# HGRN phase: token-major v and gate projections at 512 output columns, with weights streamed as two K halves and PSUM banks redistributed

A Trainium2 kernel in Tile, reviewed for correctness before it was run.

## The reference

~~~python
import math
import jax, jax.numpy as jnp
from jax import lax
import numpy as np
D_MODEL = 1024
BATCH = 1
SEQ = 2048
DEPTH = 1
DEC_BATCH = 8
DEC_SEQ = 16
PAST_LEN = 256
CHUNK = 64
MIX_WIDTH = D_MODEL
HG_WIDTH = MIX_WIDTH // 2
HG_HEAD_DIM = 128
HG_HEADS = HG_WIDTH // HG_HEAD_DIM
ATT_WIDTH = MIX_WIDTH - HG_WIDTH
ATT_HEAD_DIM = 64
ATT_HEADS = ATT_WIDTH // ATT_HEAD_DIM
LEFT_CHUNKS = 8
ATT_REACH = LEFT_CHUNKS * CHUNK
BAND = ATT_REACH + CHUNK
REL_CLIP = 128
N_REL = 2 * REL_CLIP + 1
D_FF = 4 * D_MODEL
IN_WIDTH = 4 * HG_WIDTH + 3 * ATT_WIDTH
SPLITS = [HG_WIDTH, 2 * HG_WIDTH, 3 * HG_WIDTH, 4 * HG_WIDTH,
          4 * HG_WIDTH + ATT_WIDTH, 4 * HG_WIDTH + 2 * ATT_WIDTH]
EPS = 1e-6
NEG = -1e30
kernel_name = 'hymba_hgrn2_chunkband_stream_step'
def rmsnorm(x, g):
    xf = x.astype(jnp.float32)
    y = xf * lax.rsqrt(jnp.mean(xf * xf, axis=-1, keepdims=True) + EPS)
    return (y * g.astype(jnp.float32)).astype(x.dtype)
def hgrn2_scan(q, k, v, logf, s0):
    B, T, H, DK = q.shape
    C = min(CHUNK, T)
    N = T // C
    def to_chunks(a):
        return a.reshape(B, N, C, H, a.shape[-1]).transpose(1, 0, 3, 2, 4)
    qc, kc, vc, gc = to_chunks(q), to_chunks(k), to_chunks(v), to_chunks(logf)
    causal = jnp.tril(jnp.ones((C, C), dtype=bool))[:, :, None]
    def step(S, inp):
        qb, kb, vb, gb = inp
        b = jnp.cumsum(gb, axis=2)
        inter = jnp.einsum('bhtk,bhkv->bhtv', qb * jnp.exp(b), S)
        diff = b[:, :, :, None, :] - b[:, :, None, :, :]
        decay = jnp.where(causal, jnp.exp(jnp.minimum(diff, 0.0)), 0.0)
        scores = jnp.einsum('bhtsk,bhsk->bhts', qb[:, :, :, None, :] * decay, kb)
        intra = jnp.einsum('bhts,bhsv->bhtv', scores, vb)
        b_last = b[:, :, -1:, :]
        S_new = (jnp.exp(b_last[:, :, 0, :])[..., None] * S
                 + jnp.einsum('bhsk,bhsv->bhkv', kb * jnp.exp(b_last - b), vb))
        return S_new, inter + intra
    S_fin, o = lax.scan(step, s0, (qc, kc, vc, gc))
    o = o.transpose(1, 0, 3, 2, 4).reshape(B, T, H, v.shape[-1])
    return o, S_fin
def band_attention(q, k, v, qpos, kpos, kvalid, rel_bias):
    rel = jnp.clip(kpos[None, :] - qpos[:, None], -REL_CLIP, REL_CLIP) + REL_CLIP
    bias = rel_bias.astype(jnp.float32)[:, rel]
    s = jnp.einsum('bqhd,bkhd->bhqk', q, k, preferred_element_type=jnp.float32)
    s = s * (1.0 / math.sqrt(ATT_HEAD_DIM)) + bias[None]
    s = jnp.where(kvalid[None, None, None, :], s, NEG)
    p = jax.nn.softmax(s, axis=-1)
    return jnp.einsum('bhqk,bkhd->bqhd', p.astype(v.dtype), v)
def prompt_attention(q, k, v, rel_bias):
    B, T, H, Dh = q.shape
    N = T // CHUNK
    pad = ((0, 0), (ATT_REACH, 0), (0, 0), (0, 0))
    kp = jnp.pad(k, pad)
    vp = jnp.pad(v, pad)
    qc = q.reshape(B, N, CHUNK, H, Dh).transpose(1, 0, 2, 3, 4)
    key_off = jnp.arange(BAND) - ATT_REACH
    q_off = jnp.arange(CHUNK)
    def one_chunk(args):
        c, qb = args
        start = c * CHUNK
        kb = lax.dynamic_slice_in_dim(kp, start, BAND, axis=1)
        vb = lax.dynamic_slice_in_dim(vp, start, BAND, axis=1)
        kpos = start + key_off
        return band_attention(qb, kb, vb, start + q_off, kpos, kpos >= 0, rel_bias)
    o = lax.map(one_chunk, (jnp.arange(N), qc))
    return o.transpose(1, 0, 2, 3, 4).reshape(B, T, H, Dh)
def trunk_layer(x, s0, k_past, v_past, lb, norm1_g, w_in, hg_norm_g, rel_bias,
                att_norm_g, w_out, norm2_g, w_up, w_down):
    B, T, _ = x.shape
    f32 = jnp.float32
    h = rmsnorm(x, norm1_g)
    proj = h @ w_in
    hq, hf, hi, hg, aq, ak, av = jnp.split(proj, SPLITS, axis=-1)
    fgate = lb + (1.0 - lb) * jax.nn.sigmoid(hf.astype(f32))
    logf = jnp.log(fgate)
    kk = 1.0 - fgate
    hd = lambda a: a.reshape(B, T, HG_HEADS, HG_HEAD_DIM)
    if s0 is None:
        s0 = jnp.zeros((B, HG_HEADS, HG_HEAD_DIM, HG_HEAD_DIM), f32)
    o_h, s_new = hgrn2_scan(hd(hq.astype(f32)), hd(kk), hd(hi.astype(f32)), hd(logf), s0.astype(f32))
    o_h = rmsnorm(o_h, hg_norm_g.reshape(HG_HEADS, HG_HEAD_DIM)).reshape(B, T, HG_WIDTH)
    o_h = (o_h * jax.nn.silu(hg.astype(f32))).astype(x.dtype)
    ad = lambda a: a.reshape(B, T, ATT_HEADS, ATT_HEAD_DIM)
    q, k, v = ad(aq), ad(ak), ad(av)
    if k_past is None:
        o_a = prompt_attention(q, k, v, rel_bias)
        keep = min(ATT_REACH, T)
        k_rows, v_rows = k[:, T - keep:], v[:, T - keep:]
    else:
        W = k_past.shape[1]
        k_all = jnp.concatenate([k_past.astype(k.dtype), k], axis=1)
        v_all = jnp.concatenate([v_past.astype(v.dtype), v], axis=1)
        kpos = jnp.arange(W + T) - W
        o_a = band_attention(q, k_all, v_all, jnp.arange(T), kpos,
                             jnp.ones((W + T,), dtype=bool), rel_bias)
        k_rows, v_rows = k, v
    o_a = rmsnorm(o_a.reshape(B, T, ATT_WIDTH), att_norm_g)
    x = x + jnp.concatenate([o_h, o_a.astype(x.dtype)], axis=-1) @ w_out
    u = rmsnorm(x, norm2_g) @ w_up
    x = x + jnp.square(jax.nn.relu(u)) @ w_down
    return x, s_new, k_rows, v_rows
def setup_inputs(seed: int = 0) -> dict:
    key = jax.random.key(seed)
    ks = jax.random.split(key, 16)
    n = lambda k, shape, s: (jax.random.normal(k, shape, jnp.float32) * s)
    att_cache_len = min(ATT_REACH, PAST_LEN)
    return {
        'x_prompt': n(ks[0], (BATCH, SEQ, D_MODEL), 1.0),
        'x_sample': n(ks[1], (DEC_BATCH, DEC_SEQ, D_MODEL), 1.0),
        'state_hgrn': n(ks[2], (DEPTH, DEC_BATCH, HG_HEADS, HG_HEAD_DIM, HG_HEAD_DIM), 0.5),
        'cache_k': n(ks[3], (DEPTH, DEC_BATCH, att_cache_len, ATT_HEADS, ATT_HEAD_DIM), 1.0),
        'cache_v': n(ks[4], (DEPTH, DEC_BATCH, att_cache_len, ATT_HEADS, ATT_HEAD_DIM), 1.0),
        'lb_param': n(ks[5], (DEPTH, HG_WIDTH), 0.5),
        'norm1_g': 1.0 + n(ks[6], (DEPTH, D_MODEL), 0.1),
        'w_in': n(ks[7], (DEPTH, D_MODEL, IN_WIDTH), D_MODEL ** -0.5),
        'hg_norm_g': 1.0 + n(ks[8], (DEPTH, HG_WIDTH), 0.1),
        'rel_bias': n(ks[9], (DEPTH, ATT_HEADS, N_REL), 0.5),
        'att_norm_g': 1.0 + n(ks[10], (DEPTH, ATT_WIDTH), 0.1),
        'w_out': n(ks[11], (DEPTH, MIX_WIDTH, D_MODEL), MIX_WIDTH ** -0.5),
        'norm2_g': 1.0 + n(ks[12], (DEPTH, D_MODEL), 0.1),
        'w_up': n(ks[13], (DEPTH, D_MODEL, D_FF), D_MODEL ** -0.5),
        'w_down': n(ks[14], (DEPTH, D_FF, D_MODEL), 0.5 * D_FF ** -0.5),
        'final_norm_g': 1.0 + n(ks[15], (D_MODEL,), 0.1),
    }
def reference(x_prompt, x_sample, state_hgrn, cache_k, cache_v, lb_param, norm1_g, w_in,
              hg_norm_g, rel_bias, att_norm_g, w_out, norm2_g, w_up, w_down, final_norm_g):
    sm = jax.nn.softmax(lb_param.astype(jnp.float32), axis=0)
    lbs = jnp.cumsum(sm, axis=0) - sm[0:1]
    xp, xs = x_prompt, x_sample
    sp_l, kp_l, vp_l, ss_l, ks_l, vs_l = [], [], [], [], [], []
    for l in range(DEPTH):
        lw = (lbs[l], norm1_g[l], w_in[l], hg_norm_g[l], rel_bias[l], att_norm_g[l],
              w_out[l], norm2_g[l], w_up[l], w_down[l])
        xp, sp, kp, vp = trunk_layer(xp, None, None, None, *lw)
        xs, ss, ksm, vsm = trunk_layer(xs, state_hgrn[l], cache_k[l], cache_v[l], *lw)
        sp_l.append(sp); kp_l.append(kp); vp_l.append(vp)
        ss_l.append(ss); ks_l.append(ksm); vs_l.append(vsm)
    y_prompt = rmsnorm(xp, final_norm_g)
    y_sample = rmsnorm(xs, final_norm_g)
    new_state_hgrn_prompt = jnp.stack(sp_l)
    new_cache_k_prompt = jnp.stack(kp_l)
    new_cache_v_prompt = jnp.stack(vp_l)
    new_state_hgrn_sample = jnp.stack(ss_l)
    new_cache_k_sample = jnp.stack(ks_l)
    new_cache_v_sample = jnp.stack(vs_l)
    return (y_prompt, y_sample, new_state_hgrn_prompt, new_cache_k_prompt, new_cache_v_prompt,
            new_state_hgrn_sample, new_cache_k_sample, new_cache_v_sample)
_drawn_inputs = setup_inputs
def setup_inputs(seed=0):
    import zlib
    import numpy as np
    out = dict(_drawn_inputs(seed))
    spreads = {}
    factors = {}
    for name, (base, spread) in spreads.items():
        noise = np.random.default_rng([zlib.crc32(name.encode()), seed]).standard_normal(out[name].shape)
        drawn = base * np.exp(spread * noise) if base else spread * noise
        out[name] = __import__('jax').numpy.asarray(drawn.astype(out[name].dtype))
    for name, factor in factors.items():
        out[name] = (out[name] * factor).astype(out[name].dtype)
    return out
~~~

## The kernel before

This version passed the check below.

Parts that the change does not touch are left out, as marked.

~~~python
from contextlib import ExitStack
import concourse.bass as bass
import concourse.tile as tile
from concourse import mybir
from concourse.masks import make_identity
from concourse._compat import with_exitstack
F32 = mybir.dt.float32
F32R = mybir.dt.float32r
BF16 = mybir.dt.bfloat16
U8 = mybir.dt.uint8
AF = mybir.ActivationFunctionType
ALU = mybir.AluOpType
PSUM = bass.MemoryType.PSUM
DRAM = bass.MemoryType.DRAM
P = 128
D = 1024
KT = D // P
NPT = 16
NTT = 17
HGH = 4
AH = 8
DFF = 4096
EPS = 1e-6
BIG = 1e30
WC = 256
GROUPS = [[0, 1, 16], [2, 3, 4], [5, 6, 7], [8, 9, 10], [11, 12, 13], [14, 15]]
GROUPS_M = [list(range(0, 6)), list(range(6, 12)), list(range(12, 17))]
TODO = [("p", 0), ("p", 1)]
# ... lines 29 to 31 left out
NV = 10
HN = KT * P * max(len(x) for x in GROUPS_M)
# ... lines 34 to 40 left out
def consts(c, pool):
    nc = c.nc
    c.ident = pool.tile([P, P], F32, name="ident")
    make_identity(nc, c.ident)
    c.ones = pool.tile([P, P], F32, name="ones")
    nc.gpsimd.memset(c.ones, 1.0)
    c.r1 = pool.tile([P, NTT], F32, name="r1")
    c.mhalf = pool.tile([P, 8], F32, name="mhalf")
    nc.gpsimd.memset(c.mhalf, -0.5)
def gain_tile(c, pool, name, a):
    n = a.shape[-1]
    t = pool.tile([P, n], F32, name=name)
    c.nc.sync.dma_start(out=t, in_=a.broadcast_to([P, n]))
    return t
def gain_rows(c, t, a, ps_pool, tag):
# ... lines 56 to 58 left out
    def spread():
        for o in range(0, n, 512):
            ps = ps_pool.tile([P, 512], F32, tag=tag, name="grow_ps")
# ... lines 62 to 64 left out
def rsq(c, ss, n, width, key="", r=None):
    nc = c.nc
    if r is None:
        r = c.small.tile([P, 8], F32, tag="r" + key, name="r", bufs=4)
# ... lines 69 to 72 left out
def sumsq(c, x, n, key=""):
    nc = c.nc
    junk = c.junk.tile([P, n], BF16, tag="junk" + key.replace("y", ""), name="junk")
    ss = c.small.tile([P, 1], F32, tag="ss" + key, name="ss", bufs=4)
# ... lines 77 to 80 left out
def transpose_split(c, src, hi, lo, col, nk=KT):
    nc = c.nc
    for k0 in range(0, nk, 4):
        ps = c.ps_tx.tile([P, 4, P], F32, tag=c.ps_tx_tag, name="tx")
# ... lines 85 to 122 left out
class HT:
    def __init__(self, c, tiles):
        self.c, self.tiles, self.next, self.ld = c, tiles, 0, []
        self.hi, self.lo = c.hT
    def ready(self):
        return True
    def pre(self, n=1):
        while n and len(self.ld) < len(self.tiles) and self.ready():
            self.ld.append(self.load(self.tiles[len(self.ld)]))
            n -= 1
    def add(self):
        j = self.next
        if j == len(self.tiles) or not self.ready():
            return
        self.next += 1
        self.pre(j + 1 - len(self.ld))
        self.put(self.ld[j], slice(j * P, (j + 1) * P))
        self.pre()
    def load(self, t):
        c, nc = self.c, self.c.nc
        xT = c.xin.tile([P, D], F32, tag="x", name="xT")
        nc.sync.dma_start(out=xT, in_=c.xT[t])
        xT = xT.rearrange("p (k t) -> p k t", k=KT)
        nc.gpsimd.tensor_tensor(out=xT, in0=xT, in1=c.g1[:, :, None].broadcast_to([P, KT, P]), op=ALU.mult)
        rb = c.small.tile([P, P], F32, tag="rb", name="rb", bufs=3)
        nc.scalar.activation(rb, c.ones, AF.Copy, scale=c.r1[:, t:t + 1])
        return xT, rb
    def put(self, x, col):
        c, nc = self.c, self.c.nc
        xT, rb = x
        ps = c.ps_tx.tile([P, 4, P], F32, tag=c.ps_tx_tag, name="rT")[:, 0, :]
        nc.tensor.matmul(ps, rb, c.ident, start=True, stop=True)
        nc.vector.tensor_tensor(out=xT, in0=xT, in1=ps[:, None, :].broadcast_to([P, KT, P]), op=ALU.mult)
        h = self.hi[:, :, col]
        nc.scalar.copy(h, xT)
        nc.vector.tensor_tensor(out=self.lo[:, :, col], in0=xT, in1=h.bitcast(F32), op=ALU.subtract)
class RawHT(HT):
    def load(self, t):
        c = self.c
        xT = c.xin.tile([P, D], F32, tag="x", name="xT")
        c.nc.sync.dma_start(out=xT, in_=c.xT[t])
        return xT.rearrange("p (k t) -> p k t", k=KT)
    def put(self, xT, col):
        c, nc = self.c, self.c.nc
        for k in (slice(0, 4), slice(4, 8)):
            x = xT[:, k, :]
            nc.vector.tensor_tensor(out=x, in0=x, in1=c.g1[:, k, None].broadcast_to([P, 4, P]), op=ALU.mult)
            h = self.hi[:, k, col]
            nc.scalar.copy(h, x)
            nc.vector.tensor_tensor(out=self.lo[:, k, col], in0=x, in1=h.bitcast(F32), op=ALU.subtract)
    def put_next(self):
        j = self.next
        self.next += 1
        self.put(self.ld[j], slice(j * P, (j + 1) * P))
    def scale_rows(self, out):
        c, nc = self.c, self.c.nc
        n = len(self.tiles)
        ps = c.ps_tx.tile([P, 4, P], F32, tag=c.ps_tx_tag, name="rT")
        for j, t in enumerate(self.tiles):
            rb = c.small.tile([P, P], F32, tag="rb", name="rb", bufs=3)
            nc.scalar.activation(rb, c.ones, AF.Copy, scale=c.r1[:, t:t + 1])
            nc.tensor.matmul(ps[:, j, :], rb, c.ident, start=True, stop=True)
        self.rows = out
        nc.scalar.copy(out.rearrange("p (a b) -> p a b", b=P), ps[:, :n, :])
def token_scale(c, t, x):
    rsq(c, sumsq(c, x, D), 1, D, r=c.r1[:, t:t + 1])
def token_scales(c, tiles):
    x = None
    for t in list(tiles) + [None]:
        if x is not None:
            token_scale(c, last, x)
        if t is not None:
            last, x = t, c.xst.tile([P, D], F32, tag="x", name="x")
            c.nc.scalar.dma_start(out=x, in_=rows(c, c.x_prompt, c.x_sample, t))
        yield
class OT(HT):
    def __init__(self, c, tiles, ready=lambda: True):
        super().__init__(c, tiles)
        self.ready = ready
    def load(self, t):
        c = self.c
        og = c.xin.tile([P, D], F32, tag="x", name="og")
        c.nc.sync.dma_start(out=og, in_=c.og[t * P:(t + 1) * P, :])
        return og
    def put(self, og, col):
        transpose_split(self.c, og, self.hi, self.lo, col.start)
def wpools(c, s, bufs, raws, xs):
    c.xin = s.enter_context(c.tc.tile_pool(reuse_waits="tile", name="xin", bufs=xs))
    c.junk = s.enter_context(c.tc.tile_pool(reuse_waits="tile", name="junk", bufs=1))
    c.wraw = s.enter_context(c.tc.tile_pool(reuse_waits="tile", name="wraw", bufs=raws))
    c.wsp = s.enter_context(c.tc.tile_pool(reuse_waits="tile", name="wsp", bufs=bufs))
RAW, PIECE = 1024, 512
class W:
    def __init__(self, c, w, ncol=WC, pool=None):
        nc = c.nc
        self.p = []
        self.kp = kp = PIECE // ncol
        for r0 in range(0, w.shape[1], RAW):
            raw = c.wraw.tile([P, RAW], F32, tag="wraw", name="wraw")
            nc.sync.dma_start(out=raw, in_=w[:, r0:r0 + RAW])
            for o in range(0, RAW, PIECE):
                rw = raw[:, o:o + PIECE]
                hi = (pool or c.wsp).tile([P, PIECE], F32R, tag="whi", name="whi")
                lo = (pool or c.wsp).tile([P, PIECE], F32R, tag="wlo", name="wlo")
                nc.scalar.copy(hi, rw)
                nc.vector.tensor_tensor(out=lo, in0=rw, in1=hi.bitcast(F32), op=ALU.subtract)
                self.p.append(tuple(x.rearrange("p (k c) -> p k c", k=kp) for x in (hi, lo)))
    def hi(self, k, s):
        return self.p[k // self.kp][0][:, k % self.kp, s]
    def lo(self, k, s):
        return self.p[k // self.kp][1][:, k % self.kp, s]
def wseq(c):
    srcs = [(c.w_in[i], WC) for _ in GROUPS for i in (4, 2, 3, 0, 1, 5, 6, 7)]
    for kind, _ in TODO:
        srcs += [(c.w_in[i], WC) for i in (12, 8, 9, 10, 11, 13)] if kind == "p" else \
            [(c.w_out[i], WC) for i in range(D // WC)]
    for _ in GROUPS_M:
        for fc in range(DFF // WC):
            srcs += [(c.w_up[fc], WC), (c.w_down[fc, 0], 512), (c.w_down[fc, 1], 512)]
    w = W(c, *srcs[0])
    yield None
    for x in srcs[1:]:
        nxt = W(c, *x)
        yield w
        w = nxt
    yield w
def mm3(c, ps, pairs, parts=1):
    nc = c.nc
    n = len(pairs)
    for i, (lh, ll, rh, rl) in enumerate(pairs):
        nc.tensor.matmul(ps, lh, rh, start=(i == 0), stop=False)
        nc.tensor.matmul(ps, lh, rl, start=False, stop=False)
        nc.tensor.matmul(ps, ll, rh, start=False, stop=(i == n - 1))
        if (i + 1) % (n // parts) == 0 and i + 1 < n:
            yield
PARTS = 2
Y1, Y2 = 1.7, 1.7
def proj_fm(c, w, hT, n, parts=PARTS):
    hi, lo = hT.hi, hT.lo
    for f in range(WC // P):
        fs = slice(f * P, (f + 1) * P)
        for c0, cn in splits(n):
            ps = c.ps_mm.tile([P, 512], F32, tag="mm", name="mm")[:, :cn]
            cs = slice(c0, c0 + cn)
            for _ in mm3(c, ps, [(w.hi(k, fs), w.lo(k, fs), hi[:, k, cs], lo[:, k, cs]) for k in range(KT)], parts):
                yield f, cs, None
            yield f, cs, ps
def proj_tm(c, w, hT, js, parts=PARTS):
    hi, lo = hT.hi, hT.lo
    full = slice(0, WC)
    for j in js:
        ts = slice(j * P, (j + 1) * P)
        ps = c.ps_mm.tile([P, 512], F32, tag="mm", name="mm")[:, :WC]
        for _ in mm3(c, ps, [(hi[:, k, ts], lo[:, k, ts], w.hi(k, full), w.lo(k, full)) for k in range(KT)], parts):
            yield j, None
        yield j, ps
def fm_cost(cs):
    return 0.01 * (cs.stop - cs.start) / PARTS
TM_COST = 2.6 / PARTS
def lower_bound(c, pool):
    nc = c.nc
    a = pool.tile([P, 4], F32, name="lb_a")
    e = pool.tile([P, 4], F32, name="lb_e")
    c.lb = pool.tile([P, 4], F32, name="lb")
    c.lb1 = pool.tile([P, 4], F32, name="lb1")
    row = c.small.tile([P, P], F32, tag="rb", name="rb", bufs=3)[0:4, :]
    nc.sync.dma_start(out=row, in_=c.lb_param.rearrange("o (h p) -> (o h) p", p=P))
    ps = c.ps_tx.tile([P, 4, P], F32, tag=c.ps_tx_tag, name="lbT")[:, 0, :4]
    nc.tensor.transpose(ps, row, c.ident[0:4, 0:4])
    nc.vector.tensor_copy(a, ps)
    mx = pool.tile([P, 4], F32, name="lb_m")
    nc.vector.tensor_copy(mx, a)
    nc.vector.tensor_tensor(out=a, in0=a, in1=mx, op=ALU.subtract)
    nc.scalar.activation(e, a, AF.Exp)
    nc.vector.reciprocal(a, e)
    nc.vector.tensor_tensor(out=e, in0=e, in1=a, op=ALU.mult)
    nc.vector.tensor_tensor(out=c.lb, in0=e, in1=e, op=ALU.subtract)
    nc.vector.tensor_scalar(out=c.lb1, in0=c.lb, scalar1=-1.0, scalar2=1.0, op0=ALU.mult, op1=ALU.add)
def hgrn_proj(c, gs, start):
    nc = c.nc
    hT = start
    GMAX = max(len(x) for x in GROUPS) * P
    flat = c.qf
    b = c.h0p.tile([P, HN], F32, tag="h_lo", name="bias")
    c.bias = b[:, :AH * 640].rearrange("p (h k) -> p h k", h=AH)
    c.oa = b[:, AH * 640:AH * 640 + D]
    for gi, g in enumerate(gs):
        tiles = GROUPS[gi]
        n = len(tiles) * P
        nxt = None
        g.v = [c.hv.tile([P, 512], F32, tag="v", name="v") for _ in tiles]
        def r1(j):
            return c.r1[:, tiles[j]:tiles[j] + 1]
        def tok(w, dst, ch, sig, done, pre=None):
            for j in range(len(tiles)):
                if pre:
                    pre()
                for _, ps in proj_tm(c, w, hT, [j]):
                    if ps is None:
                        yield TM_COST
                        continue
                    d = dst[j][:, ch * WC:(ch + 1) * WC]
                    if sig:
                        sg = c.sig.tile([P, 512], F32, tag="sig", name="sig")[:, :WC]
                        nc.scalar.activation(sg, ps, AF.Sigmoid, scale=1.0 if gi else r1(j))
                        nc.gpsimd.tensor_tensor(out=sg, in0=sg, in1=c.hgain[:, ch * WC:(ch + 1) * WC], op=ALU.mult)
                        if gi:
                            nc.vector.tensor_tensor(out=d, in0=ps, in1=sg, op=ALU.mult)
                        else:
                            nc.vector.scalar_tensor_tensor(out=d, in0=ps, scalar=r1(j), in1=sg,
                                                           op0=ALU.mult, op1=ALU.mult)
                    else:
                        nc.scalar.activation(d, ps, AF.Copy, scale=1.0 if gi else r1(j))
                    yield TM_COST
                done.append(j)
        w = next(c.ws)
        yield from tok(w, g.v, 0, False, [], pre=hT.add)
        if not gi:
            hT.scale_rows(c.oa[:, :n])
        scales = token_scales(c, GROUPS[gi + 1] if gi + 1 < len(gs) else [])
        o = 4 * GMAX * (gi % 2)
        g.q, g.f = (flat[:, x:x + HGH * GMAX].rearrange("p (h n) -> p h n", h=HGH)[:, :, :n]
                    for x in (2 * o, 2 * o + HGH * GMAX))
        for ch in range(2):
            w = next(c.ws)
            for f, cs, ps in proj_fm(c, w, hT, n):
                if ps is None:
                    yield fm_cost(cs)
                    continue
                h = ch * 2 + f
                sg = c.sig.tile([P, 512], F32, tag="sig", name="sig")[:, :cs.stop - cs.start]
                if gi:
                    nc.scalar.activation(sg, ps, AF.Sigmoid)
                else:
                    nc.vector.tensor_tensor(out=sg, in0=ps, in1=hT.rows[:, cs], op=ALU.mult)
                    nc.scalar.activation(sg, sg, AF.Sigmoid)
                nc.vector.tensor_scalar(out=g.f[:, h, cs], in0=sg, scalar1=c.lb1[:, h:h + 1],
                                        scalar2=c.lb[:, h:h + 1], op0=ALU.mult, op1=ALU.add)
                next(scales, None)
                yield fm_cost(cs)
        if 1 <= gi <= 4:
            att_bias(c, 2 * gi - 2, 2)
        for ch in range(2):
            w = next(c.ws)
            for f, cs, ps in proj_fm(c, w, hT, n):
                if ps is None:
                    yield fm_cost(cs)
                    continue
                if gi:
                    nc.scalar.copy(g.q[:, ch * 2 + f, cs], ps)
                else:
                    nc.vector.tensor_tensor(out=g.q[:, ch * 2 + f, cs], in0=ps, in1=hT.rows[:, cs], op=ALU.mult)
                next(scales, None)
                yield fm_cost(cs)
        g.fq = True
        if not gi:
            c.hgain_put()
        w = next(c.ws)
        yield from tok(w, g.v, 1, False, [])
        g.gate = [c.hv.tile([P, 512], F32, tag="gate", name="gate") for _ in tiles]
        for ch in range(2):
            w = next(c.ws)
            if ch:
                nxt = HT(c, GROUPS[(gi + 1) % len(gs)])
            fin = []
            for cost in tok(w, g.gate, ch, True, fin):
                if nxt and len(fin) > nxt.next:
                    nxt.add()
                    cost += 0.5
                yield cost
        g.ready = True
        hT = nxt
    yield from att_v(c, c.vt, GROUPS[0], hT)
    c.hT0 = hT
def hgrn_tile(c, g, j, t, seq):
    nc = c.nc
    sample = t == NPT
    ts = slice(j * P, (j + 1) * P)
    q, f = g.q[:, :, ts], g.f[:, :, ts]
    top = 16 if sample else P
    qp = c.hw.tile([P, HGH, P], F32, tag="qp", name="qp")
    ks = c.hw.tile([P, HGH, P], F32, tag="ks", name="ks")
    tp = c.hw.tile([P, HGH * P], F32, tag="tp", name="tp")
    sc = c.hw.tile([P, HGH, P], F32, tag="sc", name="sc")
    nc.vector.tensor_tensor(out=qp, in0=q, in1=f, op=ALU.mult)
    nc.scalar.activation(ks, f, AF.Copy, bias=1.0, scale=-1.0)
    ps = c.ps_sc.tile([P, HGH, P], F32, tag=f"sc{seq % 2}", name="ps_sc")
    for h in range(HGH):
        nc.tensor.matmul(ps[:, h, :], ks[:, h, :], q[:, h, :], start=True, stop=True)
    nc.vector.tensor_tensor(out=sc, in0=ps, in1=c.ident[:, None, :].broadcast_to([P, HGH, P]), op=ALU.mult)
    tcur, B, off, lev = f, 1, 0, 0
    while B < top:
        n2 = P // (2 * B)
        ps = c.ps_sc.tile([P, HGH, P], F32, tag=f"sc{seq % 2}", name="ps_sc")
        if B >= 32:
            for n in range(n2):
                s0, t0 = 2 * B * n, 2 * B * n + B
                for h in range(HGH):
                    nc.tensor.matmul(ps[s0:s0 + B, h, t0:t0 + B], ks[:, h, s0:s0 + B],
                                     qp[:, h, t0:t0 + B], start=True, stop=True)
                nc.scalar.copy(sc[s0:s0 + B, :, t0:t0 + B], ps[s0:s0 + B, :, t0:t0 + B])
        else:
            pc = ps.rearrange("p h t -> p (h t)")[:, :HGH * 64].rearrange("p (m b) -> p m b", b=B)
            up = qp.rearrange("p h (n two b) -> p h n two b", two=2, b=B)[:, :, :, 1, :]
            for h in range(HGH):
                nc.tensor.matmul(pc[:, h * n2:(h + 1) * n2, :], ks[:, h, :], up[:, h], start=True, stop=True)
            nc.vector.copy_predicated(sc.rearrange("p h (n two b) -> p (h n) two b", two=2, b=B)[:, :, 1, :],
                                      c.lmask[:, lev, :].rearrange("p (m b) -> p m b", b=B), pc)
        tv = tcur.rearrange("p h (n two) -> p h n two", two=2)
        if B == 1:
# ... lines 433 to 435 left out
            nc.vector.tensor_tensor(out=kv, in0=kv, in1=tv[:, :, :, 1], op=ALU.mult)
        else:
            m = HGH * n2
            qv = qp.rearrange("p h (n two b) -> p (h n) two b", two=2, b=B)[:, :, 1, :]
# ... lines 440 to 443 left out
        tn = tp[:, off:off + HGH * n2].rearrange("p (h n) -> p h n", h=HGH)
        nc.gpsimd.tensor_tensor(out=tn, in0=tv[:, :, :, 0], in1=tv[:, :, :, 1], op=ALU.mult)
        off += HGH * n2
        tcur, B, lev = tn, 2 * B, lev + 1
        yield 1.0
    while c.seq != seq or not g.ready:
        yield None
    v, gate = g.v[j], g.gate[j]
    ps = c.ps_st.tile([P, HGH, P], F32, tag="st", name="ps_kt")
    for h in range(HGH):
        nc.tensor.transpose(ps[:, h, :], ks[:, h, :], c.ident)
    kt = c.hw.tile([P, HGH, P], F32, tag="kt", name="kt", bufs=1)
    nc.scalar.copy(kt, ps)
    po = c.ps_o.tile([P, HGH, P], F32, tag="o", name="ps_o")
    vv = v.rearrange("p (h d) -> p h d", h=HGH)
    if not sample:
        first = t == 0
        for h in range(HGH):
            nc.tensor.matmul(po[:, h, :], sc[:, h, :], vv[:, h, :], start=True, stop=first)
            if not first:
                nc.tensor.matmul(po[:, h, :], qp[:, h, :], c.state[:, h, :], start=False, stop=True)
        pst = c.ps_st.tile([P, HGH, P], F32, tag="st", name="ps_st")
        for h in range(HGH):
            nc.tensor.matmul(pst[:, h, :], kt[:, h, :], vv[:, h, :], start=True, stop=True)
        if first:
            nc.vector.tensor_copy(c.state, pst)
        else:
            for h in range(HGH):
                nc.vector.scalar_tensor_tensor(out=c.state[:, h, :], in0=c.state[:, h, :],
                                               scalar=tcur[:, h, 0:1], in1=pst[:, h, :],
                                               op0=ALU.mult, op1=ALU.add)
        if t == NPT - 1:
            nc.sync.dma_start(out=c.o_sp.rearrange("h k v -> k h v"), in_=c.state)
    else:
        for h in range(HGH):
            nc.tensor.matmul(po[:, h, :], sc[:, h, :], vv[:, h, :], start=True, stop=False)
            for b0 in range(0, 8, 4):
                s0 = c.smp.tile([P, 4, P], F32, tag="s0", name="s0")
                nc.sync.dma_start(out=s0, in_=c.state_in[b0:b0 + 4, h].rearrange("b k v -> k b v"))
                qm = c.qm[b0 // 4]
                nc.vector.tensor_copy(qm.rearrange("p (b x) -> p b x", x=144)[:, :, 16 * b0:16 * b0 + 16],
                                      qp[:, h, 16 * b0:16 * b0 + 64].rearrange("p (b x) -> p b x", b=4))
                vm = c.smp.tile([P, 4, P], F32, tag="vm", name="vm")
                nc.vector.tensor_tensor(out=vm, in0=vv[:, h, None, :].broadcast_to([P, 4, P]),
                                        in1=c.brow[:, b0:b0 + 4, None].broadcast_to([P, 4, P]), op=ALU.mult)
                for b in range(4):
                    nc.tensor.matmul(po[:, h, :], qm[:, b * P:(b + 1) * P], s0[:, b, :],
                                     start=False, stop=(b0 + b == 7))
                pst = c.ps_st.tile([P, HGH, P], F32, tag="st", name="ps_st")
                nc.tensor.matmul(pst, kt[:, h, :], vm, start=True, stop=True)
                for b in range(4):
                    nc.vector.scalar_tensor_tensor(out=s0[:, b, :], in0=s0[:, b, :],
                                                   scalar=tcur[:, h, b0 + b:b0 + b + 1], in1=pst[:, b, :],
                                                   op0=ALU.mult, op1=ALU.add)
                nc.sync.dma_start(out=c.o_ss[b0:b0 + 4, h].rearrange("b k v -> k b v"), in_=s0)
                yield 0.375
    ss = c.small.tile([P, 4], F32, tag="ss4", name="ss4", bufs=4)
    junk = c.junk.tile([P, P], BF16, tag="junkh", name="junk")
# ... lines 502 to 504 left out
    ob = c.ob.tile([P, 512], F32, tag="ob", name="ob")
    for h in range(HGH):
        hs = slice(h * P, (h + 1) * P)
        nc.vector.scalar_tensor_tensor(out=ob[:, hs], in0=po[:, h, :], scalar=r[:, h:h + 1], in1=gate[:, hs],
                                       op0=ALU.mult, op1=ALU.mult)
    nc.gpsimd.dma_start(out=c.og[t * P:(t + 1) * P, 0:512], in_=ob)
    c.seq += 1
    yield 2.0
def phase_hgrn(c):
    tc, nc = c.tc, c.nc
    with ExitStack() as s:
        def pool(name, bufs, **k):
            return s.enter_context(tc.tile_pool(reuse_waits="tile", name=name, bufs=bufs, **k))
        cp = pool("h_const", 1)
        c.xst = pool("h_xst", 1)
        c.smp = pool("h_smp", 1)
        c.sig = pool("h_sig", 2)
        c.hv = pool("h_v", 7)
        c.hw = pool("h_work", 2)
        c.ob = pool("h_ob", 1)
        c.ps_mm = pool("h_psmm", 2, space=PSUM)
        c.ps_tx, c.ps_tx_tag = pool("h_pstr", 2, space=PSUM), "tx"
        c.ps_sc = pool("h_pssc", 1, space=PSUM)
        c.ps_o = pool("h_pso", 1, space=PSUM)
        c.ps_st = pool("h_psst", 1, space=PSUM)
        c.state = cp.tile([P, HGH, P], F32, name="state")
        c.qf = c.h0p.tile([P, HN], F32, tag="h_hi", name="qf")
        hT = RawHT(c, GROUPS[0])
        hT.pre()
        hT.put_next()
        next(c.ws)
        x = {}
        for j, t in enumerate(GROUPS[0]):
            x[t] = c.qf[:, j * D:(j + 1) * D]
            nc.sync.dma_start(out=x[t], in_=rows(c, c.x_prompt, c.x_sample, t))
            hT.pre()
        for t in GROUPS[0]:
            token_scale(c, t, x[t])
            if hT.next < len(hT.tiles):
                hT.put_next()
        lower_bound(c, cp)
        c.lmask = cp.tile([P, 5, HGH * 64], U8, name="lmask")
        mf = c.xst.tile([P, D], F32, tag="x", name="mf")[:, :5 * 64]
        nc.sync.dma_start(out=mf, in_=c.m_lev)
        nc.vector.tensor_copy(c.lmask.rearrange("p l (h t) -> p l h t", h=HGH),
                              mf.rearrange("p (l t) -> p l t", l=5)[:, :, None, :].broadcast_to([P, 5, HGH, 64]))
        c.brow = cp.tile([P, 8], F32, name="brow")
        nc.sync.dma_start(out=c.brow, in_=c.m_row)
        c.qm = [cp.tile([P, 4 * 144], F32, name=f"qm{i}") for i in range(2)]
        for x in c.qm:
            nc.gpsimd.memset(x, 0.0)
        c.hgain = cp.tile([P, 512], F32, name="hgain")
        c.hgain_put = gain_rows(c, c.hgain, c.hg_g, c.ps_tx, c.ps_tx_tag)
        gs = [Ctx() for _ in GROUPS]
        for g in gs:
            g.ready = g.fq = False
        def turn(act):
            while True:
                idle = True
                for x in list(act):
                    w = next(x, 0)
                    if w == 0:
                        act.remove(x)
                        return
                    if w is not None:
                        idle = False
                        yield w
                if idle:
                    yield None
        def scan():
            act, seq = [], 0
            c.seq = 0
            yield LAG1
            for g, tiles in zip(gs, GROUPS):
                while not g.fq:
                    yield None
                for j, t in enumerate(tiles):
                    if len(act) == 2:
                        yield from turn(act)
                    act.append(hgrn_tile(c, g, j, t, seq))
                    seq += 1
            while act:
                yield from turn(act)
        run(weave(hgrn_proj(c, gs, hT), 21.7, scan(), 9.0))
def att_bias(c, h0, n):
    nc = c.nc
    b = c.bias[:, h0:h0 + n, :]
    nc.sync.dma_start(out=b, in_=c.bias_p[:, h0:h0 + n, :])
    nc.vector.tensor_scalar(out=b, in0=b, scalar1=-1.0, scalar2=None, op0=ALU.mult)
    nc.vector.memset(b[0:64, :, 576:640], BIG)
    nc.vector.memset(b[64:128, :, 0:64], BIG)
def att_finish(c, o, t):
    nc = c.nc
    r = rsq(c, sumsq(c, o, 512, "a"), 1, 512, "a")
    nc.vector.scalar_tensor_tensor(out=o, in0=o, scalar=r[:, 0:1], in1=c.again, op0=ALU.mult, op1=ALU.mult)
    nc.gpsimd.dma_start(out=c.og[t * P:(t + 1) * P, 512:1024], in_=o)
def att_group(c, g, tiles):
    nc = c.nc
    tiles = [t for t in tiles if t < NPT]
    oT = c.ob.tile([P, 3, 4, P], F32, tag="oT", name="oT", bufs=1)
    rs = [c.small.tile([P, AH], F32, tag=f"rsum{j}", name="rs") for j in range(len(tiles))]
    for ft in range(4):
        while g.nk <= ft or (ft >= 2 and not g.nv):
            yield None
        poT = c.ps_po.tile([P, 4, P], F32, tag="po", name="ps_oT")
        q, ql = g.q[ft]
        for j, i in enumerate(tiles):
            nk = min(i, 4) + 1
            Wn = nk * P
            k0 = 512 + j * P + P - Wn
            b0 = 640 - Wn
            halves = [(0, 0, Wn)] if Wn <= 512 else [(0, 0, 320), (1, 320, 320)]
            qc = slice(j * P, (j + 1) * P)
            st = []
            Ss = [c.ps_s.tile([P, 2, 512], F32, tag="S", name="S") for _ in range(2)]
# ... lines 620 to 626 left out
            for e, S in enumerate(Ss):
                h = 2 * ft + e
                s = c.sp.tile([P, 640], F32, tag="s", name="s")
                m = c.small.tile([P, 1], F32, tag="m", name="m", bufs=4)
# ... lines 631 to 642 left out
            for e, (S, s) in enumerate(st):
                pt = c.pt.tile([P, 5, P], F32, tag="pt", name="pt")
# ... lines 645 to 659 left out
    for j, i in enumerate(tiles):
        ps = c.ps_po.tile([P, 4, P], F32, tag="po", name="tr")
        for ft in range(4):
            nc.tensor.transpose(ps[:, ft, :], oT[:, j, ft, :], c.ident)
        rr = c.small.tile([P, AH], F32, tag="rr", name="rr", bufs=3)
# ... lines 665 to 672 left out
def att_sample(c, qbd, kraw, vs):
    nc = c.nc
    bias = c.smp.tile([P, 272], F32, tag="sbias", name="sbias", bufs=1)
    nc.sync.dma_start(out=bias, in_=c.bias_s)
    nc.vector.tensor_scalar(out=bias, in0=bias, scalar1=-1.0, scalar2=None, op0=ALU.mult)
    oT = c.smp.tile([P, 4, P], F32, tag="oT", name="oT")
    pn = c.smp.tile([P, 8, P], F32, tag="pn", name="pn")
    for b in range(8):
        vc = c.smp.tile([P, 2, 512], F32, tag="vc", name="vc", bufs=2)
        kT = c.smp.tile([P, 4, 272], F32, tag="kT", name="kT", bufs=2)
# ... lines 683 to 685 left out
        S = c.ps_smp.tile([P, 512], F32, tag="sp", name="S")
# ... lines 687 to 689 left out
        s = c.smp.tile([P, 272], F32, tag="s", name="s")
        m = c.small.tile([P, 1], F32, tag="m", name="m", bufs=4)
        nc.vector.tensor_tensor_reduce(out=s[:, :272], in0=S[:, :272], in1=bias, scale=1.0, scalar=3e38,
                                       op0=ALU.add, op1=ALU.min, accum_out=m)
        rs = c.small.tile([P, 1], F32, tag="rs1", name="rs1", bufs=3)
        nc.scalar.activation(s[:, :272], s[:, :272], AF.Exp, bias=m, scale=-1.0, accum_out=rs)
        rr = c.small.tile([P, 1], F32, tag="rr1", name="rr1", bufs=3)
        nc.vector.reciprocal(rr, rs)
        pz = c.smp.tile([P, 3, P], F32, tag="pz", name="pz")
# ... lines 699 to 703 left out
        ps = c.ps_smp.tile([P, 4, P], F32, tag="sp", name="tr")
        for x in range(3):
            nc.tensor.transpose(ps[:, x, :], pz[:, x, :], c.ident)
        pt = c.smp.tile([P, 2, P], F32, tag="pt", name="pt")
        nc.vector.tensor_copy(pt, ps[:, :2, :])
        nc.scalar.copy(pn[:, b, :], ps[:, 2, :])
        po = c.ps_smp.tile([P, 4, P], F32, tag="sp", name="ps_os")[:, :, :32]
# ... lines 711 to 718 left out
    for ft in range(4):
        po = c.ps_smp.tile([P, 8, 32], F32, tag="sp", name="ps_on")
# ... lines 721 to 725 left out
    ps = c.ps_smp.tile([P, 4, P], F32, tag="sp", name="tr")
    for ft in range(4):
        nc.tensor.transpose(ps[:, ft, :], oT[:, ft, :], c.ident)
    o = c.smp.tile([P, 512], F32, tag="oa", name="oa")
    nc.scalar.copy(o, ps.rearrange("p a b -> p (a b)"))
    att_finish(c, o, NPT)
def att_proj(c, gs):
    todo = TODO
    fin = {t: gs[g] for g, ts in enumerate(GROUPS) for t in ts}
# ... lines 735 to 740 left out
    for i, (kind, g) in enumerate(todo):
# ... lines 742 to 747 left out
        hT = nxt
def out_group(c, oT, nxt, pool=None):
    nc = c.nc
    for ch in range(D // WC):
# ... lines 752 to 762 left out
def out_tile(c, w, oT, j, t, cs):
    nc = c.nc
    y = c.yo.tile([P, WC], F32, tag="yo", name="yo")
# ... lines 766 to 772 left out
def att_v(c, vt, tiles, hT):
    for t in tiles:
        pool = c.vp0 if len(vt) % NV < 3 else c.vp
        vt[t] = pool.tile([P, 512], F32, tag="vt", name="vt")
# ... lines 777 to 783 left out
def att_proj_group(c, gs, gi, vt, hT, nxt):
    nc = c.nc
    GMAX = max(len(x) for x in GROUPS) * P
# ... lines 787 to 797 left out
    for ch in range(2):
        w = next(c.ws)
        for f, cs, ps in proj_fm(c, w, hT, n):
# ... lines 801 to 804 left out
            q = c.qp_.tile([P, GMAX], F32R, tag="qd", name="qd")
            ql = c.qp_.tile([P, GMAX], F32R, tag="ql", name="ql")
# ... lines 807 to 810 left out
            if sample:
                qs = c.krp.tile([P, P], F32, tag="qs", name="qs", bufs=1)
# ... lines 813 to 815 left out
    for ch in range(2):
        w = next(c.ws)
        for f, cs, ps in proj_fm(c, w, hT, n):
# ... lines 819 to 822 left out
            raw = c.krp.tile([P, GMAX], F32, tag="kraw", name="kraw")[:, :n]
# ... lines 824 to 827 left out
            K = c.K[ft]
# ... lines 829 to 859 left out
def phase_att(c):
    tc, nc = c.tc, c.nc
    GMAX = max(len(x) for x in GROUPS) * P
    with ExitStack() as s:
        def pool(name, bufs, **k):
            return s.enter_context(tc.tile_pool(reuse_waits="tile", name=name, bufs=bufs, **k))
# ... lines 866 to 878 left out
        flat = c.h0p.tile([P, HN], F32R, tag="h_hi", name="K012")
        c.K = [flat[:, i * kw:(i + 1) * kw] for i in range(3)] + [cp.tile([P, kw], F32R, tag="K3", name="K3")]
        c.K = [x.rearrange("p (e n) -> p e n", e=2) for x in c.K]
        c.again = gain_tile(c, cp, "again", c.att_g)
        c.late = lambda: cp.tile([P, kw], F32, tag="K3", name="g2")[:, :D]
# ... lines 884 to 891 left out
def h_tiles(pool, g):
    g.hi, g.lo = (pool.tile([P, HN], F32R, tag=x, name=x).rearrange("p (k n) -> p k n", k=KT)
                  for x in ("h_hi", "h_lo"))
def prepare(c, tiles, g, ready=None, g2=None):
# ... lines 896 to 903 left out
    for j, t in enumerate(tiles):
        x2 = c.xin.tile([P, D], F32, tag="x", name="x2")
# ... lines 906 to 909 left out
def sample_mixer(c):
    tc, nc = c.tc, c.nc
    with ExitStack() as s:
        c.smp = s.enter_context(tc.tile_pool(reuse_waits="tile", name="s_smp", bufs=1))
        c.again = gain_tile(c, c.smp, "again", c.att_g)
        qbd = c.smp.tile([P, 4, 8, 32], F32, name="qbd")
        qs = c.smp.tile([P, 4, P], F32, name="qs")
        ksam = c.smp.tile([P, 4, P], F32, name="ksam")
        vsam = c.smp.tile([P, 512], F32, name="vsam")
# ... lines 919 to 927 left out
    with ExitStack() as s:
        op = s.enter_context(tc.tile_pool(reuse_waits="tile", name="s_oT", bufs=1))
        c.yo = s.enter_context(tc.tile_pool(name="s_yo", bufs=3))
        wp = s.enter_context(tc.tile_pool(name="s_w", bufs=4))
        o = OT(c, [14, 15, NPT])
        o.hi, o.lo = (op.tile([P, KT, 3 * P], F32R, name="sT_" + x) for x in ("hi", "lo"))
# ... lines 934 to 937 left out
def phase_mlp(c):
    tc, nc = c.tc, c.nc
    GMAX = max(len(g) for g in GROUPS_M) * P
    FC = WC
    with ExitStack() as s:
        def pool(name, bufs, **k):
            return s.enter_context(tc.tile_pool(reuse_waits="tile", name=name, bufs=bufs, **k))
# ... lines 945 to 957 left out
        def mlp(tiles, g):
            n = len(tiles) * P
            ys = []
            for fc in range(DFF // FC):
                wu = next(c.ws)
                uh = up.tile([P, FC // P, GMAX], F32R, tag="uh", name="uh")
                ul = up.tile([P, FC // P, GMAX], F32R, tag="ul", name="ul")
                for f, cs, ps in proj_fm(c, wu, g, n, 1):
                    cn = cs.stop - cs.start
                    u2 = wp.tile([P, 384], F32, tag="u2", name="u2")[:, :cn]
# ... lines 968 to 976 left out
                if not fc:
                    for t in tiles:
                        y = yp.tile([P, D], F32, tag="y", name="y")
# ... lines 980 to 983 left out
                for j, y in enumerate(ys):
                    ts = slice(j * P, (j + 1) * P)
                    for dc, w in enumerate(wd):
                        ps = c.ps_mm.tile([P, 512], F32, tag="mm", name="mm")
# ... lines 988 to 1009 left out
def hymba_kernel(ctx, tc, x_prompt, x_sample, state_hgrn, cache_k, cache_v, lb_param, norm1_g, w_in,
# ... lines 1011 to 1021 left out
    def pool(name, bufs, **k):
        return ctx.enter_context(tc.tile_pool(reuse_waits="tile", name=name, bufs=bufs, **k))
# ... lines 1024 to 1027 left out
    c.og = dram.tile([NTT * P, D], F32, name="og") if dbg is None else dbg
    c.x1 = dram.tile([NTT * P, D], F32, name="x1")
    c.sq, c.sk = (dram.tile([4, P, P], F32, name=x) for x in ("sq", "sk"))
    c.sv = dram.tile([P, 512], F32, name="sv")
# ... lines 1032 to 1034 left out
    c.g1 = const.tile([P, KT], F32, name="g1")
# ... lines 1036 to 1038 left out
    with ExitStack() as s:
        c.vp0 = s.enter_context(tc.tile_pool(reuse_waits="tile", name="v0", bufs=3))
        hTp = s.enter_context(tc.tile_pool(reuse_waits="tile", name="hT", bufs=1))
        n = max(len(x) for x in GROUPS) * P
        c.hT = [hTp.tile([P, KT, n], F32R, name="hT_" + x) for x in ("hi", "lo")]
# ... lines 1044 to 1049 left out
_OUTS = [(2048, 1024), (128, 1024), (4, 128, 128), (512, 512), (512, 512),
# ... lines 1051 to 1084 left out
def kernel(**inputs):
# ... lines 1086 to 1090 left out
    for name, a in _layout(inputs):
        arrays["in_" + name] = a
        args.append(nc.dram_tensor("in_" + name, a.shape, mybir.dt.from_np(a.dtype), kind="ExternalInput").ap())
    for i, shape in enumerate(_OUTS):
        args.append(nc.dram_tensor(f"out_{i}", shape, F32, kind="ExternalOutput").ap())
# ... lines 1096 to 1103 left out
~~~

## The change

The v and gate projections of the HGRN phase used 256-column weight blocks, so each matmul streamed 256 columns. The new version joins two neighbouring blocks into 512 columns and streams them as two halves of the contraction, so each stationary load of `hT` serves twice the columns. The partial sums of a group's tiles (up to three) stay open in PSUM between the halves. To pay for that, `h_psmm` grows to three banks and `h_pstr` shrinks to one, while each weight object keeps the same number of raw and split pieces.

~~~diff
--- before.py
+++ after.py
@@ -221,29 +221,51 @@
             raw = c.wraw.tile([P, RAW], F32, tag="wraw", name="wraw")
             nc.sync.dma_start(out=raw, in_=w[:, r0:r0 + RAW])
             for o in range(0, RAW, PIECE):
                 rw = raw[:, o:o + PIECE]
-                hi = (pool or c.wsp).tile([P, PIECE], F32R, tag="whi", name="whi")
-                lo = (pool or c.wsp).tile([P, PIECE], F32R, tag="wlo", name="wlo")
-                nc.scalar.copy(hi, rw)
-                nc.vector.tensor_tensor(out=lo, in0=rw, in1=hi.bitcast(F32), op=ALU.subtract)
-                self.p.append(tuple(x.rearrange("p (k c) -> p k c", k=kp) for x in (hi, lo)))
+                self.p.append(tuple(x.rearrange("p (k c) -> p k c", k=kp)
+                                    for x in wsplit(c, raw[:, o:o + PIECE], pool)))
     def hi(self, k, s):
         return self.p[k // self.kp][0][:, k % self.kp, s]
     def lo(self, k, s):
         return self.p[k // self.kp][1][:, k % self.kp, s]
+def wsplit(c, rw, pool=None):
+    nc = c.nc
+    hi = (pool or c.wsp).tile([P, PIECE], F32R, tag="whi", name="whi")
+    lo = (pool or c.wsp).tile([P, PIECE], F32R, tag="wlo", name="wlo")
+    h, l = hi, lo
+    if len(rw.shape) == 3:
+        h, l = (x.rearrange("p (c n) -> p c n", c=2) for x in (hi, lo))
+    nc.scalar.copy(h, rw)
+    nc.vector.tensor_tensor(out=l, in0=rw, in1=h.bitcast(F32), op=ALU.subtract)
+    return hi, lo
+class W2(W):
+    def __init__(self, c, w, half):
+        self.kp = 1
+        self.p = []
+        for k0 in range(4 * half, 4 * half + 4, 2):
+            raw = c.wraw.tile([P, RAW], F32, tag="wraw", name="wraw")
+            c.nc.sync.dma_start(out=raw.rearrange("p (c x) -> p c x", c=2),
+                                in_=w[:, :, k0 * WC:(k0 + 2) * WC].rearrange("c p x -> p c x"))
+            r = raw.rearrange("p (c k n) -> p c k n", c=2, k=2)
+            for k in range(2):
+                self.p.append(tuple(x.rearrange("p (k c) -> p k c", k=1) for x in wsplit(c, r[:, :, k, :])))
+W512 = slice(0, 512)
 def wseq(c):
-    srcs = [(c.w_in[i], WC) for _ in GROUPS for i in (4, 2, 3, 0, 1, 5, 6, 7)]
+    srcs = []
+    for _ in GROUPS:
+        srcs += [(c.w_in[4:6], 0), (c.w_in[4:6], 1)] + [(c.w_in[i], WC) for i in (2, 3, 0, 1)] + \
+            [(c.w_in[6:8], 0), (c.w_in[6:8], 1)]
     for kind, _ in TODO:
         srcs += [(c.w_in[i], WC) for i in (12, 8, 9, 10, 11, 13)] if kind == "p" else \
             [(c.w_out[i], WC) for i in range(D // WC)]
     for _ in GROUPS_M:
         for fc in range(DFF // WC):
             srcs += [(c.w_up[fc], WC), (c.w_down[fc, 0], 512), (c.w_down[fc, 1], 512)]
-    w = W(c, *srcs[0])
+    w = W2(c, *srcs[0])
     yield None
     for x in srcs[1:]:
-        nxt = W(c, *x)
+        nxt = (W2 if len(x[0].shape) == 3 else W)(c, *x)
         yield w
         w = nxt
     yield w
 def mm3(c, ps, pairs, parts=1):
@@ -308,36 +330,45 @@
     c.oa = b[:, AH * 640:AH * 640 + D]
     for gi, g in enumerate(gs):
         tiles = GROUPS[gi]
         n = len(tiles) * P
-        nxt = None
         g.v = [c.hv.tile([P, 512], F32, tag="v", name="v") for _ in tiles]
         def r1(j):
             return c.r1[:, tiles[j]:tiles[j] + 1]
-        def tok(w, dst, ch, sig, done, pre=None):
-            for j in range(len(tiles)):
-                if pre:
-                    pre()
-                for _, ps in proj_tm(c, w, hT, [j]):
-                    if ps is None:
+        def tok(dst, sig, done, pre=None):
+            pss = []
+            for half in range(2):
+                w = next(c.ws)
+                for j in range(len(tiles)):
+                    if not half:
+                        if pre:
+                            pre()
+                        pss.append(c.ps_mm.tile([P, 512], F32, tag="mm", name="mm"))
+                    ps = pss[j]
+                    ts = slice(j * P, (j + 1) * P)
+                    for k in range(4):
+                        kk = 4 * half + k
+                        hi, lo = hT.hi[:, kk, ts], hT.lo[:, kk, ts]
+                        nc.tensor.matmul(ps, hi, w.hi(k, W512), start=(kk == 0), stop=False)
+                        nc.tensor.matmul(ps, hi, w.lo(k, W512), start=False, stop=False)
+                        nc.tensor.matmul(ps, lo, w.hi(k, W512), start=False, stop=(kk == KT - 1))
+                        if k == 1 or (k == 3 and not half):
+                            yield TM_COST
+                    if half:
+                        if sig:
+                            sg = c.sig.tile([P, 512], F32, tag="sig", name="sig")
+                            nc.scalar.activation(sg, ps, AF.Sigmoid, scale=1.0 if gi else r1(j))
+                            nc.gpsimd.tensor_tensor(out=sg, in0=sg, in1=c.hgain, op=ALU.mult)
+                            if gi:
+                                nc.vector.tensor_tensor(out=dst[j], in0=ps, in1=sg, op=ALU.mult)
+                            else:
+                                nc.vector.scalar_tensor_tensor(out=dst[j], in0=ps, scalar=r1(j), in1=sg,
+                                                               op0=ALU.mult, op1=ALU.mult)
+                        else:
+                            nc.scalar.activation(dst[j], ps, AF.Copy, scale=1.0 if gi else r1(j))
                         yield TM_COST
-                        continue
-                    d = dst[j][:, ch * WC:(ch + 1) * WC]
-                    if sig:
-                        sg = c.sig.tile([P, 512], F32, tag="sig", name="sig")[:, :WC]
-                        nc.scalar.activation(sg, ps, AF.Sigmoid, scale=1.0 if gi else r1(j))
-                        nc.gpsimd.tensor_tensor(out=sg, in0=sg, in1=c.hgain[:, ch * WC:(ch + 1) * WC], op=ALU.mult)
-                        if gi:
-                            nc.vector.tensor_tensor(out=d, in0=ps, in1=sg, op=ALU.mult)
-                        else:
-                            nc.vector.scalar_tensor_tensor(out=d, in0=ps, scalar=r1(j), in1=sg,
-                                                           op0=ALU.mult, op1=ALU.mult)
-                    else:
-                        nc.scalar.activation(d, ps, AF.Copy, scale=1.0 if gi else r1(j))
-                    yield TM_COST
-                done.append(j)
-        w = next(c.ws)
-        yield from tok(w, g.v, 0, False, [], pre=hT.add)
+                        done.append(j)
+        yield from tok(g.v, False, [], pre=hT.add)
         if not gi:
             hT.scale_rows(c.oa[:, :n])
         scales = token_scales(c, GROUPS[gi + 1] if gi + 1 < len(gs) else [])
         o = 4 * GMAX * (gi % 2)
@@ -376,21 +407,16 @@
                 yield fm_cost(cs)
         g.fq = True
         if not gi:
             c.hgain_put()
-        w = next(c.ws)
-        yield from tok(w, g.v, 1, False, [])
         g.gate = [c.hv.tile([P, 512], F32, tag="gate", name="gate") for _ in tiles]
-        for ch in range(2):
-            w = next(c.ws)
-            if ch:
-                nxt = HT(c, GROUPS[(gi + 1) % len(gs)])
-            fin = []
-            for cost in tok(w, g.gate, ch, True, fin):
-                if nxt and len(fin) > nxt.next:
-                    nxt.add()
-                    cost += 0.5
-                yield cost
+        nxt = HT(c, GROUPS[(gi + 1) % len(gs)])
+        fin = []
+        for cost in tok(g.gate, True, fin):
+            if len(fin) > nxt.next:
+                nxt.add()
+                cost += 0.5
+            yield cost
         g.ready = True
         hT = nxt
     yield from att_v(c, c.vt, GROUPS[0], hT)
     c.hT0 = hT
@@ -521,10 +547,10 @@
         c.sig = pool("h_sig", 2)
         c.hv = pool("h_v", 7)
         c.hw = pool("h_work", 2)
         c.ob = pool("h_ob", 1)
-        c.ps_mm = pool("h_psmm", 2, space=PSUM)
-        c.ps_tx, c.ps_tx_tag = pool("h_pstr", 2, space=PSUM), "tx"
+        c.ps_mm = pool("h_psmm", 3, space=PSUM)
+        c.ps_tx, c.ps_tx_tag = pool("h_pstr", 1, space=PSUM), "tx"
         c.ps_sc = pool("h_pssc", 1, space=PSUM)
         c.ps_o = pool("h_pso", 1, space=PSUM)
         c.ps_st = pool("h_psst", 1, space=PSUM)
         c.state = cp.tile([P, HGH, P], F32, name="state")
~~~

## The check

The check is the build for the chip, then a run in the instruction-level simulator with its race detector on. The run must end, and the outputs must be finite and agree with the reference within bounds. The ways it can end:

A. it passes
B. a data race: two accesses to the same memory (SBUF, PSUM or DRAM) that nothing orders, a PSUM bank conflict among them
C. a semaphore race: a wait that different increments can meet, or an increment or clear that is not ordered with a wait and can change what the wait sees
D. deadlock or hang: instructions wait on each other for ever, whether the build finds the cycle, the simulator stops, or the run times out
E. NaN or inf turns up in an output or on the way
F. wrong values: finite, but they differ from the reference by more than the check allows
G. a read of memory that was never written or still holds another tile's data, or an access out of bounds
H. the build refuses the kernel: no space, an operand or instruction that the hardware rules do not allow, or a check of the builder such as low-precision accumulation
I. the chip stops the program with an error

## The review, before the run

**PSUM budget.** Before, the pools took mm 2, tx 2, `sc0`/`sc1` 2, o 1 and st 1, which is 8 banks. After, they take 3 + 1 + 2 + 1 + 1 = 8. Each `pss` tile is [P, 512] fp32, 2 KiB, exactly one bank.

**Open accumulations.** `tok` opens one bank per tile. `GROUPS` never exceeds three tiles, so three slots suffice. Nothing else takes `c.ps_mm` between the halves: `next(c.ws)` emits only DMA, ScalarE and VectorE work, `HT.put` uses `ps_tx`, and the scan uses `ps_sc`, `ps_o` and `ps_st`. `start=(kk == 0)` fires once per bank and `stop=(kk == KT - 1)` once. The Trainium skill's PSUM page says a first matmul clears written-bits over its own bank only, so three groups in three banks cannot disturb one another.

**One `ps_tx` slot.** `HT.put`, `scale_rows` and `lower_bound` each fill one tile and drain it before the next. `gain_rows` allocates one per 512 columns, and `hgain` has 512; its elided lines are taken to drain that tile. `rb` tiles are written in the same order as their matmuls into `ps_tx`, so no cycle forms.

**Weight order.** `wseq` gives v0, v1, 2, 3, 0, 1, gate0, gate1: eight objects per group. The consumer calls `next(c.ws)` 2 + 2 + 2 + 2 times. The first object is built before `yield None`, now as `W2`. The following (12, 8, …) sequence stays aligned.

**Weight slots.** `W2` makes two raws and four hi/lo pairs, the same as a 256-column `W`. All four pairs are used for every `j` and are then dead. Half 1 never needs half 0's pieces, so holding PSUM open adds no slot dependency.

**Layout.** `w_in[4:6]` is [2, P, 2048]. The slice `k0 * WC:(k0 + 2) * WC` gives (c, p, (k n)), which lands in `raw` as (c k n). `r[:, :, k, :]` is [P, 2, 256], and `hi` viewed as `(c n)` puts block 4 in columns 0–255 and block 5 in 256–511. That is the channel order of v, and of gate for 6:8. With `kp = 1`, `w.hi(k, W512)` takes piece k, and `kk = 4 * half + k` matches it. The DMA fills all 1024 columns of `raw`. Bitcasting a strided 3-D view was already done in `HT.put`.

**Overwriting `hT`.** `nxt.add()` rewrites column block j of the single `hT` buffer. `done.append(j)` runs only in half 1, after all eight k of tile j were issued, so the write follows every reader in code order and Tile adds the wait. For three tiles, two adds happen in the gate loop. The third comes from `pre=hT.add` at j=0 of the next v pass, before tile 2's matmuls. Group 0's `RawHT` is already complete.

**Scan against projection.** This place deserves the least trust. `c.qf` is double-buffered by plain slices, so code order decides what the scan reads.
- The token cost per three-tile group is still 24 × `TM_COST`.
- Group gi+2's first `g.f` write now comes after a full v pass (15.6) instead of half of one (7.8), so the margin grows.
- `g.fq` comes 7.8 later, but a tile's second part was already gated by `g.ready` at the group's end.
- v needs its eighth slot in group gi+2, which waits on a group-gi scan tile that uses no `ps_mm` bank. No cycle.

**Evacuation.** `sig` tiles are already [P, 512], `c.hgain` is 512 wide, and it is filled by `hgain_put()` before group 0's gate pass. ScalarE's sigmoid, GpSimd's multiply and VectorE's PSUM read are chained through `sg`. `r1` for the next group is finished by the eight `next(scales)` calls; four are needed.

**Numerics.** The order over k and the three split products per k are unchanged. N = 512 stays within one bank and was already used with `w_down`.

Remaining doubt lies in elided code: `weave`, `LAG1` and the `wpools` sizes.

A 0.90, B 0.01, C 0.01, D 0.03, E 0.005, F 0.02, G 0.01, H 0.01, I 0.005

Forecast: A.

## The result

The version passed the check. It also gave the right result on a Trainium2 chip.

## Which parts matter

Each of these was run through the same check:

- the change without its part at lines 225 to 229 (from `hi = (pool or c.wsp).tile([P, PIECE], F32R, tag="whi", name="whi")`) of the kernel before: passed the check
- the change without its part at lines 316 to 339 (from `def tok(w, dst, ch, sig, done, pre=None):`) of the kernel before: was refused by the build ("IndexError: list index out of range /   line 360, in hgrn_proj: yield from tok(w, g.v, 0, False, [], pre=hT.add) /   line 341, in tok: for _, ps in proj_tm(c, w, hT, [j]):")

## Why

**Three partial sums held open.** `tok` writes one `ps_mm` tile per token tile in half 0 and reads it only in half 1. No `GROUPS` entry has more than three tiles, and `c.ps_mm = pool("h_psmm", 3, space=PSUM)` gives three banks. `HT.put` and `scale_rows` draw from `ps_tx`, and the visible scan code from `ps_sc`, `ps_o` and `ps_st`.

With two banks, the first matmul of the third tile in half 0 would need the slot of the first tile. That tile's last reader stands later in code order, in half 1. The earlier instruction would wait for a later one, and the build could find a slot deadlock unless Tile can move that later work forward (not run).

**The banks paid for.** mm went from 2 to 3 and tx from 2 to 1, so the sum stays at 8. One tx bank is enough for `HT.put`, `scale_rows` and `lower_bound`, because each drains its tile before the next one is first written; the drain in `gain_rows` is left out above. Raising `h_psmm` alone would have asked for nine banks (not run).

**Accumulation flags.** `start=(kk == 0)` uses the global index `kk = 4 * half + k`, so half 1 adds onto half 0. Using `k == 0` instead would have discarded half 0's sum on the chip (not run). The tiles lie in separate banks, so one tile's start cannot clear another's written-bits.

**Weight pieces match the consumer.** `W2` makes two raws and four hi/lo pairs, each pair covering one k and 512 columns. The run with the old `tok` and its old call, but the new weight stream, was refused with "IndexError: list index out of range" inside `proj_tm`. The old loop asks for all eight k, while a `W2` has four pieces with `kp = 1`. This shows that stream and consumer must change together; it says nothing about PSUM or `hT` ordering.

The run that kept the inline split in `W` passed. For `W`, `wsplit` is therefore only a refactor.

**Column order.** The DMA lays `raw` out as (c k n). `r[:, :, k, :]` picks both blocks of one k, and the (c n) view places block 4 in columns 0–255 and block 5 in 256–511. Exchanging c and k inside the parentheses of the view `r` would have mixed column blocks with contraction rows and still built (not run).

**Overwriting `hT`.** The `HT` objects of this phase share `c.hT`. `done.append(j)` sits under `if half`, after the last matmul of tile j, and `nxt.add()` fires only when `len(fin) > nxt.next`. With three tiles, column 0 is rewritten after tile 1's first two k of half 1, column 1 after tile 2's, and column 2 at the start of the next v pass. Appending in half 0 would have put the next group's data in front of half 1's reads (not run).

**Scan distance.** Per three-tile group, v and gate still yield 24 × `TM_COST`. The eighth v tile is first written in the third group, after 9 yields instead of 3. The eighth gate tile comes after 21 instead of 15. In a three-tile group the first write to a reused half of `c.qf` comes 7.8 cost units later. These reuses have moved later by the projection's own count; `g.fq` also comes 7.8 later, while `g.ready` stays at the group's end.

**Not settled.** `weave`, `LAG1` and the pool sizes in `wpools` callers are left out above, so the actual interleaving cannot be read from the code printed here. No run isolates the PSUM split or the `done` placement.

## On a chip

The Trainium skill's PSUM page says data and written-bits persist between kernels. By the code, each `tok` sum opens with `start=(kk == 0)` and so does not depend on that state, and the chip run gave the right result.

## The review in hindsight

The forecast was right. Two steps decided it. The first was the bank count, with the remark that "`GROUPS` never exceeds three tiles, so three slots suffice", combined with a check that no visible code takes `ps_mm` between the halves. The second was the `hT` overwrite, traced to `done.append(j)` in half 1 and followed add by add into the next v pass.

The step "`w.hi(k, W512)` takes piece k" names the dependence that the refused run exposes: a consumer of all eight k cannot use a four-piece `W2`.

The review rightly put its least trust in the scan's use of `c.qf` and computed that the margin grows. It showed less for the v slots: it argued "No cycle" without counting when the eighth slot is claimed. Counting the yields (9 against 3, and 21 against 15 for gate) shows that those claims also move later by the projection's own count, which adds to the argument given. Its remaining doubt lay in elided code, where it belonged.

## What to carry to other kernels

When a matmul loop is split so that partial sums stay open across an outer step, count the open tiles against the pool's slots, and check that the start flag uses the global contraction index. Change the weight container and its consumer together: the run with the old consumer failed on an index. Where an input buffer is refilled as tiles finish, make sure "finished" is recorded only after the tile's last read in the last pass that reads it.
